# Down projection: the units' second-operand sum moves to an accumulating GpSimd DMA, with the unit pieces reordered and the sum counts changed

A Trainium2 kernel in raw Bass, reviewed for correctness before it was run.

## The reference

~~~python
import jax, jax.numpy as jnp
from jax import lax
import numpy as np
D_MODEL = 2048
BATCH = 1
SEQ = 256
DEPTH = 1
N_ATTN_HEADS = 8
HEAD_DIM = 128
ATTN_WIDTH = N_ATTN_HEADS * HEAD_DIM
POOL_WIDTH = D_MODEL - ATTN_WIDTH
POOL_WINDOWS = (2, 4, 8, 16)
N_POOL_GROUPS = len(POOL_WINDOWS)
POOL_GROUP_DIM = POOL_WIDTH // N_POOL_GROUPS
MIX_WIDTH = ATTN_WIDTH + POOL_WIDTH
IN_PROJ_WIDTH = 3 * ATTN_WIDTH + POOL_WIDTH
MOBA_BLOCK = 256
MOBA_TOPK = 3
Q_CHUNK = 32
ROT_DIM = HEAD_DIM // 4
ROPE_THETA = 500000.0
D_FF = 5632
EPS = 1e-6
NEG_INF = -1e30
MAX_POS_OFFSET = 1024
kernel_name = "hymba_moba_pool_macaron_layer"
def rmsnorm(x, gain):
    xf = x.astype(jnp.float32)
    inv = lax.rsqrt(jnp.mean(xf * xf, axis=-1, keepdims=True) + EPS)
    return (xf * inv * gain.astype(jnp.float32)).astype(x.dtype)
def swiglu(h, w_gate, w_up, w_down):
    return (jax.nn.silu(h @ w_gate) * (h @ w_up)) @ w_down
def partial_rope(x, positions):
    inv_freq = ROPE_THETA ** (-jnp.arange(0, ROT_DIM, 2, dtype=jnp.float32) / ROT_DIM)
    ang = positions.astype(jnp.float32)[:, None, :, None] * inv_freq
    cos, sin = jnp.cos(ang), jnp.sin(ang)
    xr = x[..., :ROT_DIM].astype(jnp.float32)
    x1, x2 = xr[..., :ROT_DIM // 2], xr[..., ROT_DIM // 2:]
    rot = jnp.concatenate([x1 * cos - x2 * sin, x2 * cos + x1 * sin], axis=-1).astype(x.dtype)
    return jnp.concatenate([rot, x[..., ROT_DIM:]], axis=-1)
def moba_attention(q, k, v):
    B, H, S, Dh = q.shape
    nb = -(-S // MOBA_BLOCK)
    s_pad = nb * MOBA_BLOCK
    pad = ((0, 0), (0, 0), (0, s_pad - S), (0, 0))
    kb = jnp.pad(k, pad).reshape(B, H, nb, MOBA_BLOCK, Dh)
    vb = jnp.pad(v, pad).reshape(B, H, nb, MOBA_BLOCK, Dh)
    k_mean = jnp.mean(kb.astype(jnp.float32), axis=3)
    topk = min(MOBA_TOPK, nb)
    scale = HEAD_DIM ** -0.5
    n_chunks = S // Q_CHUNK
    q_chunks = q.reshape(B, H, n_chunks, Q_CHUNK, Dh).transpose(2, 0, 1, 3, 4)
    b_idx = jnp.arange(B)[:, None, None, None]
    h_idx = jnp.arange(H)[None, :, None, None]
    block_ids = jnp.arange(nb)
    def chunk_attn(args):
        c, qc = args
        q_start = c * Q_CHUNK
        qblk = q_start // MOBA_BLOCK
        gate = jnp.einsum('bhqd,bhnd->bhqn', qc.astype(jnp.float32), k_mean)
        gate = jnp.where(block_ids < qblk, gate, NEG_INF)
        _, sel = lax.top_k(gate, topk)
        sel_valid = sel < qblk
        k_sel = kb[b_idx, h_idx, sel]
        v_sel = vb[b_idx, h_idx, sel]
        s_sel = jnp.einsum('bhqd,bhqjpd->bhqjp', qc, k_sel).astype(jnp.float32) * scale
        s_sel = jnp.where(sel_valid[..., None], s_sel, NEG_INF).reshape(B, H, Q_CHUNK, topk * MOBA_BLOCK)
        k_own = lax.dynamic_index_in_dim(kb, qblk, axis=2, keepdims=False)
        v_own = lax.dynamic_index_in_dim(vb, qblk, axis=2, keepdims=False)
        s_own = jnp.einsum('bhqd,bhpd->bhqp', qc, k_own).astype(jnp.float32) * scale
        q_pos = q_start + jnp.arange(Q_CHUNK)
        k_pos = qblk * MOBA_BLOCK + jnp.arange(MOBA_BLOCK)
        s_own = jnp.where(k_pos[None, :] <= q_pos[:, None], s_own, NEG_INF)
        p = jax.nn.softmax(jnp.concatenate([s_sel, s_own], axis=-1), axis=-1)
        p_sel = p[..., :topk * MOBA_BLOCK].reshape(B, H, Q_CHUNK, topk, MOBA_BLOCK).astype(v.dtype)
        p_own = p[..., topk * MOBA_BLOCK:].astype(v.dtype)
        return (jnp.einsum('bhqjp,bhqjpd->bhqd', p_sel, v_sel)
                + jnp.einsum('bhqp,bhpd->bhqd', p_own, v_own))
    out = lax.map(chunk_attn, (jnp.arange(n_chunks), q_chunks))
    return out.transpose(1, 2, 0, 3, 4).reshape(B, H, S, Dh)
def multiscale_pool(u, pool_w, pool_scale):
    B, S, _ = u.shape
    ug = u.reshape(B, S, N_POOL_GROUPS, POOL_GROUP_DIM).astype(jnp.float32)
    csum = jnp.pad(jnp.cumsum(ug, axis=1), ((0, 0), (1, 0), (0, 0), (0, 0)))
    t = jnp.arange(S)
    windows = jnp.array(POOL_WINDOWS, dtype=jnp.int32)
    start = jnp.maximum(t[:, None] + 1 - windows[None, :], 0)
    count = (t[:, None] + 1 - start).astype(jnp.float32)
    g_idx = jnp.arange(N_POOL_GROUPS)[None, :]
    window_sum = csum[:, 1:] - csum[:, start, g_idx]
    pooled = (window_sum / count[None, :, :, None] - ug).astype(u.dtype)
    y = jnp.einsum('bsgc,gcd->bsgd', pooled, pool_w).reshape(B, S, POOL_WIDTH)
    return y * pool_scale
def setup_inputs(seed: int = 0) -> dict:
    key = jax.random.key(seed)
    ks = jax.random.split(key, 20)
    f32 = jnp.float32
    def normal(k, shape, fan_in):
        return jax.random.normal(k, shape, f32) * (fan_in ** -0.5)
    def gain(k, shape):
        return 1.0 + 0.02 * jax.random.normal(k, shape, f32)
    x = jax.random.normal(ks[0], (BATCH, SEQ, D_MODEL), f32)
    offsets = jax.random.randint(ks[1], (BATCH, 1), 0, MAX_POS_OFFSET, dtype=jnp.int32)
    positions = (jnp.arange(SEQ, dtype=jnp.int32)[None, :] + offsets).astype(jnp.int32)
    return {
        "x": x,
        "positions": positions,
        "norm_ffn1": gain(ks[2], (DEPTH, D_MODEL)),
        "w1_gate": normal(ks[3], (DEPTH, D_MODEL, D_FF), D_MODEL),
        "w1_up": normal(ks[4], (DEPTH, D_MODEL, D_FF), D_MODEL),
        "w1_down": normal(ks[5], (DEPTH, D_FF, D_MODEL), D_FF),
        "norm_mix": gain(ks[6], (DEPTH, D_MODEL)),
        "w_in": normal(ks[7], (DEPTH, D_MODEL, IN_PROJ_WIDTH), D_MODEL),
        "pool_w": normal(ks[8], (DEPTH, N_POOL_GROUPS, POOL_GROUP_DIM, POOL_GROUP_DIM), POOL_GROUP_DIM),
        "pool_scale": 1.0 + 0.1 * jax.random.normal(ks[9], (DEPTH, POOL_WIDTH), f32),
        "w_out": normal(ks[10], (DEPTH, MIX_WIDTH, D_MODEL), MIX_WIDTH),
        "norm_ffn2": gain(ks[11], (DEPTH, D_MODEL)),
        "w2_gate": normal(ks[12], (DEPTH, D_MODEL, D_FF), D_MODEL),
        "w2_up": normal(ks[13], (DEPTH, D_MODEL, D_FF), D_MODEL),
        "w2_down": normal(ks[14], (DEPTH, D_FF, D_MODEL), D_FF),
        "norm_final": gain(ks[15], (D_MODEL,)),
    }
def reference(x, positions, norm_ffn1, w1_gate, w1_up, w1_down, norm_mix, w_in, pool_w,
              pool_scale, w_out, norm_ffn2, w2_gate, w2_up, w2_down, norm_final):
    B, S, _ = x.shape
    for l in range(DEPTH):
        x = x + 0.5 * swiglu(rmsnorm(x, norm_ffn1[l]), w1_gate[l], w1_up[l], w1_down[l])
        h = rmsnorm(x, norm_mix[l])
        proj = h @ w_in[l]
        q, k, v, u = jnp.split(proj, [ATTN_WIDTH, 2 * ATTN_WIDTH, 3 * ATTN_WIDTH], axis=-1)
        to_heads = lambda t: t.reshape(B, S, N_ATTN_HEADS, HEAD_DIM).transpose(0, 2, 1, 3)
        q = partial_rope(to_heads(q), positions)
        k = partial_rope(to_heads(k), positions)
        attn = moba_attention(q, k, to_heads(v))
        attn = attn.transpose(0, 2, 1, 3).reshape(B, S, ATTN_WIDTH)
        pooled = multiscale_pool(u, pool_w[l], pool_scale[l])
        x = x + jnp.concatenate([attn, pooled], axis=-1) @ w_out[l]
        x = x + 0.5 * swiglu(rmsnorm(x, norm_ffn2[l]), w2_gate[l], w2_up[l], w2_down[l])
    return rmsnorm(x, norm_final)
_drawn_inputs = setup_inputs
def setup_inputs(seed=0):
    import zlib
    import numpy as np
    out = dict(_drawn_inputs(seed))
    spreads = {}
    factors = {'norm_ffn1': 6.471, 'norm_mix': 5.027, 'norm_ffn2': 8.0, 'norm_final': 2.747}
    for name, (base, spread) in spreads.items():
        noise = np.random.default_rng([zlib.crc32(name.encode()), seed]).standard_normal(out[name].shape)
        drawn = base * np.exp(spread * noise) if base else spread * noise
        out[name] = __import__('jax').numpy.asarray(drawn.astype(out[name].dtype))
    for name, factor in factors.items():
        out[name] = (out[name] * factor).astype(out[name].dtype)
    return out
~~~

## The kernel before

This version passed the check below.

Parts that the change does not touch are left out, as marked.

~~~python
from contextlib import ExitStack
import numpy as np
import concourse.bass as bass
from concourse import mybir
F32 = mybir.dt.float32
F32R = mybir.dt.float32r
I32 = mybir.dt.int32
ALU = mybir.AluOpType
ACT = mybir.ActivationFunctionType
AX_X = mybir.AxisListType.X
P = 128
D = 2048
S = 256
FF = 5632
HEADS = 8
HD = 128
AW = HEADS * HD
WINDOWS = (2, 4, 8, 16)
GROUPS = len(WINDOWS)
ROT = HD // 4
THETA = 500000.0
EPS = 1e-6
MASKED = -1e30
SCALE = HD ** -0.5
KT = D // P
FT = FF // P
SB = 4
QCOLS = SB * P
GATE_SBS = FF // QCOLS
PIECE_K = 2
SB_PIECES = KT // PIECE_K
BY_TILE = 2
TURNED_BY_PE = 6
GATE, UP = 0, 1
FIRST_ORDER = tuple((part, n) for n in range(TURNED_BY_PE) for part in (GATE, UP)) \
    + tuple((part, n) for part in (GATE, UP) for n in range(TURNED_BY_PE, SB_PIECES))
FIRST_GATE_END = 2 * TURNED_BY_PE + 2
FIRST_TURN_AT, FIRST_SQUARES = 6, 3
GROUP_COLS = 2 * P
RAW_SLOTS = 4
SPLIT_SLOTS = 4
TURN = 2 * RAW_SLOTS
PIECE = PIECE_K * QCOLS
ROW_BLOCKS = D // QCOLS
BLOCK_PIECES = FT // PIECE_K
ROW_PIECES = ROW_BLOCKS * BLOCK_PIECES
GATE_TURNS = 2 * GATE_SBS * SB_PIECES // TURN
FFN_TURNS = GATE_TURNS + ROW_PIECES // TURN
MID_TURNS = 12
MID_TURN = FFN_TURNS
MID_PIECES = MID_TURNS * TURN
FAST_SBS = GATE_SBS - 1
PAIRS = 3
ORDER = ("F0", "G8", "G10", "G12", "G14", "F1", "B0", "G6", "B1", "F3", "U6", "T1", "B21", "F2", "T2",
         "T4", "U8", "T3", "U10", "U12", "B22", "U14")
FAST_PIECES = len(ORDER)
GATE_PIECES = (GATE_SBS - FAST_SBS) * 2 * SB_PIECES + FAST_SBS * FAST_PIECES
UNITS = 6
PAIR_CHUNKS = tuple((0, kc) for kc in range(3, 7)) \
    + tuple(chunk for i in range(UNITS)
            for chunk in (("unit", i), *(((0, 2 * i + 7), (0, 2 * i + 8)) if i < 2 else
                                         ((1, 2 * i - 1), (1, 2 * i)))))
ROW_CHUNKS = tuple((nb, kc) for nb in (2, 3) for kc in range(FT // 4))
SECOND_CHUNKS = tuple((2, kc) for kc in range(3, 7)) \
    + tuple(chunk for i in range(UNITS)
            for chunk in (("second", i), (2, i + 7) if i < 4 else (3, i - 1))) \
    + tuple((3, kc) for kc in range(5, FT // 4))
def halves_of(chunks):
    return tuple((c, half) for c in chunks for half in range(2))
UNIT_PARTS = ((0, "F0"), (1, 0), (0, "F1"), (0, "F2"), (1, 1), (0, "F3"))
PAIR_PARTS = halves_of(range(4)) \
    + tuple((c + dc, part) for c in range(4, 4 + 3 * UNITS, 3)
            for dc, part in UNIT_PARTS + ((2, 0), (2, 1)))
ROW_PARTS = halves_of(range(22, 44))
SECOND_PARTS = halves_of(range(22, 26)) \
    + tuple((c + dc, part) for c in range(26, 26 + 2 * UNITS, 2) for dc, part in UNIT_PARTS) \
    + halves_of(range(26 + 2 * UNITS, 44))
DOWN_CHUNKS = (PAIR_CHUNKS + ROW_CHUNKS, PAIR_CHUNKS + SECOND_CHUNKS)
DOWN_PIECES = (PAIR_PARTS + ROW_PARTS, PAIR_PARTS + SECOND_PARTS)
DOWN_COUNT = tuple(len(pieces) for pieces in DOWN_PIECES)
DOWN_LAST = tuple(tuple(max(p for p, piece in enumerate(pieces) if piece[0] == c)
                        for c in range(44)) for pieces in DOWN_PIECES)
PAIR_PIECES = 8 + 8 * UNITS
SECOND_LAST = PAIR_PIECES + 8 + 6 * UNITS
ROW_FORMS_AT = (5, 20, 36)
ROW_LAST_H_AT = 16
ROW_P1_AT = (54, SECOND_LAST - 2)
FOLD_AT = (PAIR_PIECES + 4, SECOND_LAST + 4)
BLOCK_ADDS = ({0: PAIR_PIECES, 1: PAIR_PIECES + 3, 2: PAIR_PIECES + BLOCK_PIECES + 3},
              {0: PAIR_PIECES, 1: PAIR_PIECES + 3, 2: SECOND_LAST + 3})
BLOCK_ENDS = ((PAIR_PIECES - 2, PAIR_PIECES, PAIR_PIECES + BLOCK_PIECES),
              (PAIR_PIECES - 2, PAIR_PIECES, SECOND_LAST))
BLOCK_TURNS_AT = (PAIR_PIECES + 8, PAIR_PIECES + 18, PAIR_PIECES + BLOCK_PIECES + 6)
BLOCK_FEEDS = (PAIR_PIECES + 17, PAIR_PIECES + BLOCK_PIECES + 5, PAIR_PIECES + BLOCK_PIECES + 15)
BLOCK_SQUARES = ((PAIR_PIECES + 9, PAIR_PIECES + 13, PAIR_PIECES + BLOCK_PIECES + 7),
                 (PAIR_PIECES + 9, PAIR_PIECES + 13, SECOND_LAST + 9))
BLOCK_GAINS = (SECOND_LAST + 8, SECOND_LAST + 9, SECOND_LAST + 10)
MID_FIRST = GATE_PIECES + DOWN_COUNT[0]
CHUNK_OF = {"F0": ("g1", 0), "F2": ("u1", 1), "F3": ("g1", 0), "G6": ("g1", 2), "U6": ("u1", 2),
# ... lines 100 to 103 left out
NARROW = ("F2", "B0", "B1")
SLOT_OF = {"g1": 0, "u2": 0, "u1": 1, "u3": 1, "g2": 2, "g0": 2, "g3": 3, "u0": 3}
SECOND = ("g0", "u0", "u2", "u3")
LOADS = (("g1", -6), ("g2", -2), ("u1", -1), ("g3", 0), ("g0", 3), ("u0", 5), ("u2", 10), ("u3", 14))
SUMS = ("t1_far", "t3_far", "t2_far", "t4_far", "t1", "t2", "t4")
SPLIT_BEFORE = {"t1_far": "F0", "t2_far": "F1", "t1": "B1", "t2": "T1", "t4": "B21"}
SUM_FOR = {"F1": "t3_far", "F3": "t4_far", "T1": "t1", "T2": "t2", "T4": "t4"}
# ... lines 111 to 115 left out
ROW_COLS = (0, 2 * AW, AW, QCOLS, AW + QCOLS, 2 * AW + QCOLS)
ROW_BANKS = (4, 6, 0, 2, 6, 0)
ROW_ORDER = tuple((b, kc) for kcs in ((0, 1, 2), (3,)) for b in (Q0, V0) for kc in kcs) \
    + tuple((b, kc) for b in (K0, Q1, K1, V1) for kc in range(4))
ROW_ENDS = (14, 16, 24, 32, 40, 48)
QK_BLOCKS, V_BLOCKS = (Q0, K0, Q1, K1), (V0, V1)
U_PIECES = 4
U_GROUPS = (3, 2, 1, 0)
U_BANKS = (6, 0, 6, 0)
U_READ_AT = tuple(U0 + U_PIECES * (j + 1) + 3 for j in range(GROUPS))
NEAR_AT = {65: 1, 67: 0}
ROTATE_AT = (18, 28, 36, 44)
ROW_AT = 40
W_BANKS = (4, 6, 4, 6)
W0_ORDER = (0, 1, 3, 2)
HEAD_STEP = 3
SCORES_AT, TURN_AT, VALUES_AT = 36, 39, 42
KEYS = ((0, P), (P, 3 * P))
MIX_AT, MIXED_AT = 67, 71
MIX_GROUPS, MIX_BANKS = (2, 3, 0, 1), (6, 0, 0, 2)
MIX_WEIGHTS_AT = (60, 61)
POOLED_AT = {67: (3, 2), 69: (1, 0)}
GATE_BANK, UP_BANK = 0, 2
BY_BLOCK = tuple((part, kc) for blocks in ((0, 1, 2), (3,)) for part in ("gate", "up")
                 for kc in blocks)
DOWN_BANKS = (0, 2, 0, 2)
SQUARE_AT, ADD_AT = 7, 3
TURN_H_AT, TURN_STEPS, SILU_AT = 4, 8, 12
EXCHANGED = 16 * 16
RESTORE_AT = (6, 7, 8, 9)
FORMS_AT = 13
LAST_TURN_AT, LAST_FEED_AT = 4, 12
SQ = 32
TAIL_PIECES = 4
STORED = ((0, S, 1, 0), (QCOLS, 2 * QCOLS, 0, 1), (S, QCOLS, 2, 0), (3 * QCOLS, D, 3, 0),
          (2 * QCOLS, 3 * QCOLS, 0, 2))
SCALED_BY_ACT = (slice(QCOLS, 2 * QCOLS), slice(2 * QCOLS, 3 * QCOLS))
SCALED_BY_DVE = (slice(0, S), slice(S, QCOLS), slice(3 * QCOLS, D))
LAST_HALVES = (slice(3 * QCOLS, 3 * QCOLS + S), slice(3 * QCOLS + S, D))
ROOT_D = float(np.sqrt(D))
EARLY_MEAN_AT = SECOND_LAST + 11
TWO_PI = 2 * np.pi
PI_A = 6.28125
PI_B = float(np.float32(np.round((TWO_PI - PI_A) * 2.0 ** 20) / 2.0 ** 20))
PI_C = float(np.float32(TWO_PI - PI_A - PI_B))
ROUND_MAGIC = 1.5 * 2.0 ** 23
PI_32 = float(np.nextafter(np.float32(np.pi), np.float32(0)))
def layer_kernel(nc, x, positions, norm_ffn1, w1_gate, w1_up, w1_down, norm_mix, w_in, pool_w,
                 pool_scale, w_out, norm_ffn2, w2_gate, w2_up, w2_down, norm_final,
                 c_ident, c_mask, c_ratio, c_freq, out):
    with ExitStack() as ctx:
# ... lines 167 to 239 left out
        x_saved = nc.dram_tensor("x_saved", (S, D), F32, kind="Internal").ap()
        banks = ctx.enter_context(nc.psum_tensor("banks", [P, 8, 512], F32))
        def sem(name):
            return ctx.enter_context(nc.semaphore(name))
# ... lines 244 to 267 left out
        t3_landed = sem("t3_landed")
        x_stored = sem("x_stored")
        x_restored = sem("x_restored")
        whole_act_ready = sem("whole_act_ready")
        form_step = sem("form_step")
        raw_forms_ready = sem("raw_forms_ready")
        forms_hi_ready = sem("forms_hi_ready")
        forms_ready = sem("forms_ready")
        p1_copied = sem("p1_copied")
        row_whole_ready = sem("row_whole_ready")
        row_form_step = sem("row_form_step")
        raw_row_forms_ready = sem("raw_row_forms_ready")
        row_forms_hi_ready = sem("row_forms_hi_ready")
        row_forms_ready = sem("row_forms_ready")
        row_summed = sem("row_summed")
        row_p1_copied = sem("row_p1_copied")
        row_folded = sem("row_folded")
        fold_step = sem("fold_step")
        merged = sem("merged")
        folded = sem("folded")
        h_turned = sem("h_turned")
        h_hi_ready = sem("h_hi_ready")
        h_ready = sem("h_ready")
        block_added = sem("block_added")
        block_squared = sem("block_squared")
        block_gained = sem("block_gained")
        sums_added = sem("sums_added")
        sum_begun = sem("sum_begun")
        last_added = sem("last_added")
        last_squared = sem("last_squared")
        whole_ready = sem("whole_ready")
# ... lines 299 to 350 left out
        W_ADDED = 2 * ROW_BLOCKS
# ... lines 352 to 365 left out
        def fast_split(part, p, shift):
# ... lines 367 to 369 left out
            return part[:, slot, 0:width_of(ORDER[p])]
        def net(f):
            return f["sb"] // GATE_SBS
        def down_raw(f, p):
# ... lines 374 to 381 left out
        def down_split(half, f, p):
# ... lines 383 to 385 left out
            return slot[:, 0:QCOLS] if part == "F2" else slot
        def is_unit(nb):
            return nb in ("unit", "second")
        def unit_count(f, nb, i):
            return UNITS * (net(f) + (nb == "second")) + i
        def folds_before(f, second):
# ... lines 392 to 396 left out
        def _(sp):
            def load(dst, src, first, c, wait=True):
                if wait:
                    sp.wait_ge(lo_ready, first + 2 * c - 2 * RAW_SLOTS + 2)
                sp.dma_start(dst, src).then_inc(raw_landed[c % RAW_SLOTS], 16)
            def load_wide(w, kc, col, first, c, wait=True):
                load(raw[:, c % RAW_SLOTS, :].rearrange("p (t n) -> p t n", n=QCOLS),
                     w[kc * 4 * P:(kc + 1) * 4 * P, bass.ds(col, QCOLS)]
# ... lines 405 to 410 left out
            def load_fast(f, i, shift):
                first = fast_first(f, i)
                for chunk, free in LOADS:
# ... lines 414 to 416 left out
                    sp.dma_start(raw[:, slot, :].rearrange("p (t n) -> p t n", n=QCOLS),
                                 f[part][kc * 4 * P:(kc + 1) * 4 * P, QCOLS:]
                                 [:, bass.ds((i - 1) * QCOLS, QCOLS)]
                                 .rearrange("(t p) n -> p t n", p=P)).then_inc(raw_landed[slot], 16)
            def load_gate_up_by_block(f):
                for c, (part, kc) in enumerate(BY_BLOCK):
                    load_wide(f[part], kc, 0, f["first"], c)
            def load_start():
# ... lines 425 to 428 left out
                def half_chunk(p):
# ... lines 430 to 432 left out
                    sp.dma_start(raw[:, p // 2 % RAW_SLOTS, p % 2 * PIECE:(p % 2 + 1) * PIECE]
                                 .rearrange("p (t n) -> p t n", n=QCOLS),
                                 (w1_gate, w1_up)[part][2 * n * P:2 * (n + 1) * P, 0:QCOLS]
                                 .rearrange("(t p) n -> p t n", p=P))\
                      .then_inc((half_landed, raw_landed)[p % 2][p // 2 % RAW_SLOTS], 16)
                sp.dma_start(ident[:, :], c_ident).then_inc(first_const_landed, 16)
                x_pair(0)
                sp.dma_start(raw[:, 0, 0:QCOLS], w1_gate[0:P, 0:QCOLS]).then_inc(first_tile_landed, 16)
                sp.dma_start(raw[:, 0, QCOLS:PIECE], w1_gate[P:2 * P, 0:QCOLS])\
                  .then_inc(half_landed[0], 16)
# ... lines 443 to 458 left out
            def load_down(f):
                first = f["first"] + GATE_PIECES
                for c, (nb, kc) in enumerate(DOWN_CHUNKS[net(f)]):
# ... lines 462 to 470 left out
                    if c < RAW_SLOTS:
                        sp.wait_ge(lo_ready, first + 2 * c - 2 * RAW_SLOTS + 2)
                    else:
                        sp.wait_ge(lo_ready, first + DOWN_LAST[net(f)][c - RAW_SLOTS] + 1)
# ... lines 475 to 517 left out
        def _(pe):
# ... lines 519 to 696 left out
            def down_rows(f, t, p, nb, kc, half):
                k, pair = 4 * kc + 2 * half, nb < 2 or net(f) == 1
                begin = (12, (FT, 12)[t])[nb % 2] if pair else 0
                return rows_of(t, p % SPLIT_SLOTS, DOWN_BANKS[nb], h, (k, k + 1), begin,
                               FT if pair and nb % 2 == 0 else FT - 1)
            def down(f):
                first, sb, count = f["first"] + GATE_PIECES, f["sb"] + GATE_SBS, DOWN_COUNT[net(f)]
                chunks, pieces, begun = DOWN_CHUNKS[net(f)], DOWN_PIECES[net(f)], set()
                pe.wait_ge(silu_ready, sb)
                for p, (c, part) in enumerate(pieces):
                    nb, kc = chunks[c]
                    if nb == 0:
                        pe.wait_ge(h_ready, f["sb"] + kc + 1)
                    if nb == "unit" and kc == 0 and part == "F2":
                        pe.wait_ge(product_ready, sb)
                    if nb == "unit" and part == "F1":
                        pe.wait_ge(row_forms_ready, len(ROW_FORMS_AT) * net(f) + kc // 2 + 1)
                    if nb == "second" and kc == 0 and part == "F0":
                        pe.wait_ge(row_folded, 8 * (folds_before(f, 0) + 1))
                        pe.wait_ge(block_added, f["added"] + 4)
                    if nb in (2, 3) and nb not in begun:
                        begun.add(nb)
                        pe.wait_ge(block_added, f["added"] + 2 * (nb - 1))
                    pe.wait_ge(lo_ready, first + p + 1)
                    if is_unit(nb):
                        unit_piece(part, kc, p % SPLIT_SLOTS).then_inc(piece_used, 1)
                    elif f["turn"] == 0 or p < count - TAIL_PIECES:
                        for t in range(2):
                            mm = down_rows(f, t, p, nb, kc, part)
                        mm.then_inc(piece_used, 1)
                    else:
# ... lines 728 to 858 left out
        def _(act_e):
            def round_piece(turn, first, p, fresh=False):
                s = p % SPLIT_SLOTS
                if fresh:
                    act_e.wait_ge((half_landed, raw_landed)[p % 2][p // 2 % RAW_SLOTS],
                                  (p // TURN + 1) * 16)
                elif p % 2 == 0:
                    act_e.wait_ge(raw_landed[(p // 2) % RAW_SLOTS], (turn + p // TURN + 1) * 16)
                if not (fresh and p < SPLIT_SLOTS):
                    act_e.wait_ge(piece_used, first + p - SPLIT_SLOTS + 1)
# ... lines 869 to 871 left out
            def round_tile(p, k):
                if p == 0:
                    act_e.wait_ge((first_tile_landed, half_landed[0])[k], 16)
                else:
                    act_e.wait_ge(raw_landed[0], 16)
                off = p * PIECE + k * QCOLS
                act_e.activation(w_hi[:, p, k * QCOLS:(k + 1) * QCOLS], raw[:, 0, off:off + QCOLS],
# ... lines 879 to 964 left out
            def round_fast(turn, first, nth, p, shift):
# ... lines 966 to 971 left out
                else:
                    chunk = CHUNK_OF[name][0]
                    act_e.wait_ge(raw_landed[raw_slot(chunk, shift)],
                                  (turn + (2 if chunk in SECOND else 1)) * 16)
                act_e.activation(fast_split(w_hi, p, shift), fast_raw(name, shift),
# ... lines 977 to 988 left out
            def fast_gate_up(f, i, shift):
                turn, first, fi = f["turn"] + 2 * i, fast_first(f, i), f["sb"] + i
                nth = f["fast"] + i - 1
                for p, name in enumerate(ORDER):
                    round_fast(turn, first, nth, p, shift)
                    if name == COPY_P1_AT:
                        copy_p1(first, fi)
                    if name == ROUND_FAST_AT:
                        round_h(fi - 1, SB * i - SB, turned)
                silu_fast(merges_of(f, i))
            def round_down(turn, f, first, p):
                c, part = DOWN_PIECES[net(f)][p]
                act_e.wait_ge(raw_landed[c % RAW_SLOTS], (turn + c // RAW_SLOTS + 1) * 16)
                act_e.wait_ge(piece_used, first + p - SPLIT_SLOTS + 1)
                if part in ("F1", "F3"):
                    act_e.wait_ge(row_summed, 4 * unit_count(f, *DOWN_CHUNKS[net(f)][c])
                                  + (2 if part == "F1" else 4))
                act_e.activation(down_split(w_hi, f, p), down_raw(f, p),
                                 ACT.Copy).then_inc(hi_ready, 1)
            def round_row_forms(f, n):
                act_e.wait_ge(raw_row_forms_ready, len(ROW_FORMS_AT) * net(f) + n + 1)
                act_e.activation(row_forms[:, 0, :, 2 * n:2 * n + 2, :], raw_row_forms[:, :, :, :],
                                 ACT.Copy).then_inc(row_forms_hi_ready, 1)
            def copy_row_p1(f, first, second):
                last = (1 + 3 * UNITS, 24 + 2 * UNITS)[second]
                act_e.wait_ge(piece_used, first + DOWN_PIECES[net(f)].index((last, "F0")) + 1)
                if second:
                    act_e.wait_ge(block_squared, 2 * ROW_BLOCKS * 3 + 4)
                else:
                    act_e.wait_ge(raw_row_forms_ready, len(ROW_FORMS_AT) * (net(f) + 1))
                act_e.activation(gu[:, 0, :], banks[:, P1_BANK, :],
                                 ACT.Copy).then_inc(row_p1_copied, 1)
            def down(f):
                turn, first = f["turn"] + GATE_TURNS, f["first"] + GATE_PIECES
                sb = f["sb"] + GATE_SBS
                for p in range(DOWN_COUNT[net(f)]):
# ... lines 1025 to 1040 left out
                    if p in BLOCK_SQUARES[net(f)]:
                        nb = BLOCK_SQUARES[net(f)].index(p)
                        act_e.wait_ge(block_added, f["added"] + 2 * nb + 2)
                        act_e.wait_ge(row_folded, 8 * (folds_before(f, nb == 2 and net(f)) + 1))
                        square_block(f["norm"] + 1, nb)
            def last_rows(t):
# ... lines 1047 to 1171 left out
        def _(dve):
            def split_piece(first, p):
# ... lines 1174 to 1176 left out
                dve.tensor_tensor(w_lo[:, s, :], raw[:, (p // 2) % RAW_SLOTS, off:off + PIECE],
                                  w_hi[:, s, :].bitcast(F32), ALU.subtract).then_inc(lo_ready, 1)
            def split_tile(p, k):
                dve.wait_ge((tile_hi_ready, hi_ready)[k], p + 1)
                w, off = slice(k * QCOLS, (k + 1) * QCOLS), p * PIECE + k * QCOLS
                dve.tensor_tensor(w_lo[:, p, w], raw[:, 0, off:off + QCOLS],
                                  w_hi[:, p, w].bitcast(F32),
                                  ALU.subtract).then_inc((tile_lo_ready, lo_ready)[k], 1)
            def feed_pair(norm, k, srcs):
                dve.wait_ge(act_hi_ready, norm * KT + k + 2)
                for j, src in enumerate(srcs):
                    dve.scalar_tensor_tensor(
                        act[:, k + j, S:2 * S], src, gains[:, norm * KT + k + j:norm * KT + k + j + 1],
                        act[:, k + j, 0:S].bitcast(F32), ALU.mult, ALU.subtract).then_inc(act_ready, 1)
            def feed_block(norm, nb, src=x_block):
                for kk in (0, 2):
# ... lines 1193 to 1295 left out
            def make_forms(f):
# ... lines 1297 to 1312 left out
                for near, far, pairs in ((slice(0, 2), slice(2, 4), slice(0, 2)),
# ... lines 1314 to 1319 left out
                    dve.tensor_tensor(s7, a21, a11, ALU.subtract)
                    dve.tensor_tensor(s12, a12, s2, ALU.subtract).then_inc(raw_forms_ready, 1)
            def split_forms(f):
                n = f["fast"] // FAST_SBS + 1
                dve.wait_ge(forms_hi_ready, n)
                dve.wait_ge(raw_forms_ready, 2 * n)
                dve.tensor_tensor(forms[:, 1, :, :, :], raw_forms[:, :, :, :],
                                  forms[:, 0, :, :, :].bitcast(F32),
                                  ALU.subtract).then_inc(forms_ready, 1)
                dve.wait_ge(forms_ready, n)
                dve.memset(folds[:, :, :], 0.0).then_inc(folded, 1)
            def add_sum(name, first, nth, turn, shift):
# ... lines 1332 to 1337 left out
                if name == "t1_far":
                    for c in ("g1", "u1"):
                        dve.wait_ge(raw_landed[raw_slot(c, shift)], (turn + 1) * 16)
                    dst, src = tile(g1, 0), tile(u1, 0)
                elif name == "t3_far":
                    dve.wait_ge(summed, done + 1)
                    dst, src = tile(u1, 0), tile(u1, 1)
                elif name == "t2_far":
                    dve.wait_ge(summed, done + 1)
                    dst, src = tile(g1, 0), tile(u1, 1)
                elif name == "t4_far":
                    dve.wait_ge(summed, done + 3)
                    dst, src = tile(g1, 1), tile(g1, 0)
                elif name == "t1":
                    for c in ("g0", "u0"):
                        dve.wait_ge(raw_landed[raw_slot(c, shift)], (turn + 2) * 16)
                    dst, src = g0[:, low], u0[:, low]
                elif name == "t2":
                    dve.wait_ge(summed, done + 5)
                    dst, src = g0[:, low], u0[:, high]
                else:
                    dve.wait_ge(summed, done + 6)
                    dst, src = g0[:, high], g0[:, low]
                dve.tensor_tensor(dst, dst, src, ALU.add).then_inc(summed, 1)
            def split_fast(first, p, shift):
                dve.wait_ge(hi_ready, first + p + 1)
                dve.tensor_tensor(fast_split(w_lo, p, shift), fast_raw(ORDER[p], shift),
                                  fast_split(w_hi, p, shift).bitcast(F32),
                                  ALU.subtract).then_inc(lo_ready, 1)
            def merge(first, merges):
                dve.wait_ge(piece_used, first)
# ... lines 1369 to 1383 left out
            def fold_v(first, nth):
                dve.wait_ge(piece_used, first + ORDER.index("T2") + 1)
                dve.tensor_tensor(gu[:, 1, :], banks[:, R6_BANK, :], folds[:, 1, :],
                                  ALU.subtract).then_inc(fold_step, 1)
            def fold_v_n5(nth):
                dve.wait_ge(fold_step, 4 * nth + 2)
# ... lines 1390 to 1436 left out
            def split_down(f, first, p):
                dve.wait_ge(hi_ready, first + p + 1)
                dve.tensor_tensor(down_split(w_lo, f, p), down_raw(f, p),
                                  down_split(w_hi, f, p).bitcast(F32),
                                  ALU.subtract).then_inc(lo_ready, 1)
            row_form_steps = [0]
            def make_row_forms(f, n):
# ... lines 1444 to 1449 left out
                dve.wait_ge(h_ready, f["sb"] + n + 1)
                dve.wait_ge(row_forms_ready, done)
                if n == 0:
                    dve.wait_ge(h_squared, f["sb"] + GATE_SBS)
                    dve.wait_ge(piece_used, f["first"] + GATE_PIECES)
                whole = gu[:, :, :].rearrange("p a (b n) -> p (a b) n", n=S)
                dve.tensor_tensor(whole, h[:, tiles, 0:S].bitcast(F32),
                                  h[:, tiles, S:2 * S].bitcast(F32),
                                  ALU.add).then_inc(row_whole_ready, 1)
                dve.wait_ge(row_whole_ready, done + 1)
                pairs = gu[:, :, :].rearrange("p i (k t n) -> p i k t n", k=2, t=2)
                a11, a21 = (pairs[:, :, 0, t, :] for t in range(2))
                a12, a22 = (pairs[:, :, 1, t, :] for t in range(2))
                s5, s7, s2, s12 = (raw_row_forms[:, m, :, :] for m in range(4))
                stepped(dve.tensor_tensor(s5, a21, a22, ALU.subtract))
                stepped(dve.tensor_tensor(s2, a11, s5, ALU.subtract))
                stepped(dve.tensor_tensor(s7, a21, a11, ALU.subtract))
                dve.tensor_tensor(s12, a12, s2, ALU.subtract).then_inc(raw_row_forms_ready, 1)
            def split_row_forms(f, n):
                done = len(ROW_FORMS_AT) * net(f) + n
                dve.wait_ge(row_forms_hi_ready, done + 1)
                dve.wait_ge(raw_row_forms_ready, done + 1)
                dve.tensor_tensor(row_forms[:, 1, :, 2 * n:2 * n + 2, :], raw_row_forms[:, :, :, :],
                                  row_forms[:, 0, :, 2 * n:2 * n + 2, :].bitcast(F32),
                                  ALU.subtract).then_inc(row_forms_ready, 1)
            def add_row_sums(f, first, p):
                c, part = DOWN_PIECES[net(f)][p]
                done = 4 * unit_count(f, *DOWN_CHUNKS[net(f)][c])
                w11, w12, w21, w22 = (raw[:, c % RAW_SLOTS, n * QCOLS:(n + 1) * QCOLS]
                                      for n in range(4))
                dve.wait_ge(lo_ready, first + p + 1)
                if part == "F0":
                    dve.tensor_tensor(w11, w11, w12, ALU.add).then_inc(row_summed, 1)
                    dve.wait_ge(row_summed, done + 1)
                    dve.tensor_tensor(w12, w12, w22, ALU.add).then_inc(row_summed, 1)
                else:
                    dve.wait_ge(row_summed, done + 2)
                    dve.tensor_tensor(w11, w11, w22, ALU.add).then_inc(row_summed, 1)
                    dve.wait_ge(row_summed, done + 3)
                    dve.tensor_tensor(w21, w21, w11, ALU.add).then_inc(row_summed, 1)
            def fold_rows(f, n, second):
                done = 8 * folds_before(f, second) + 2 * n
                rows = [[xr[:, t, nb * QCOLS:(nb + 1) * QCOLS]
                         for nb in (2 * second, 2 * second + 1)] for t in range(2)]
                low, high = gu[:, 0, :], gu[:, 1, :]
                def add_half(row, part, weight):
                    return dve.scalar_tensor_tensor(row, part, weight, row, ALU.mult, ALU.add)
                dve.wait_ge(block_added, f["added"] + 4 + 2 * second)
                dve.wait_ge(row_folded, done)
                if n == 0:
                    dve.wait_ge(row_p1_copied, folds_before(f, second) + 1)
                    add_half(rows[0][0], low, 0.5).then_inc(row_folded, 1)
                    dve.wait_ge(row_folded, done + 1)
                    dve.tensor_tensor(low, banks[:, R6_BANK, :], low,
                                      ALU.subtract).then_inc(row_folded, 1)
                elif n == 1:
                    dve.tensor_tensor(high, banks[:, N5_BANK, :], low,
                                      ALU.add).then_inc(row_folded, 1)
                    dve.wait_ge(row_folded, done + 1)
                    dve.tensor_tensor(low, banks[:, N7_BANK, :], low,
                                      ALU.add).then_inc(row_folded, 1)
                elif n == 2:
                    add_half(rows[0][1], high, 0.5).then_inc(row_folded, 1)
                    add_half(rows[1][0], low, -0.5).then_inc(row_folded, 1)
                else:
                    dve.tensor_tensor(high, banks[:, N7_BANK, :], high,
                                      ALU.add).then_inc(row_folded, 1)
                    dve.wait_ge(row_folded, done + 1)
                    add_half(rows[1][1], high, 0.5).then_inc(row_folded, 1)
            def down(f):
                first, sb = f["first"] + GATE_PIECES, f["sb"] + GATE_SBS
                for p, (c, part) in enumerate(DOWN_PIECES[net(f)]):
                    split_down(f, first, p)
                    if p == ADD_AT:
                        merge(first, merges_of(f, GATE_SBS))
                        merged_product(sb - 1, merges_of(f, GATE_SBS))
                    if p == TURN_H_AT:
                        square_h(sb - 1)
                    if part in ("F0", "F1"):
                        add_row_sums(f, first, p)
                    if p in ROW_FORMS_AT:
                        make_row_forms(f, ROW_FORMS_AT.index(p))
                    if p - 3 in ROW_FORMS_AT:
                        split_row_forms(f, ROW_FORMS_AT.index(p - 3))
                    if p == ROW_LAST_H_AT + 1:
                        split_h(sb - 1, FT - SB, last_turned)
                    for nb, at_piece in BLOCK_ADDS[net(f)].items():
                        if p == at_piece:
                            dve.wait_ge(x_restored, (net(f) + 1) * 16 * len(RESTORE_AT))
                            add_block(nb, DOWN_BANKS[nb], 0.5, first + BLOCK_ENDS[net(f)][nb])
                    for second in range(1 + net(f)):
                        if 0 <= p - FOLD_AT[second] < 4:
                            fold_rows(f, p - FOLD_AT[second], second)
                    if f["turn"] == 0:
# ... lines 1544 to 1654 left out
            def near_window(g):
# ... lines 1656 to 1673 left out
                dve.scalar_tensor_tensor(own, cur, 1.0 / WINDOWS[g], own, ALU.mult,
                                         ALU.subtract).then_inc(pooled_lo_groups, 1)
            def middle():
                for p in range(MID_PIECES):
# ... lines 1678 to 1744 left out
                    if (p - VALUES_AT - 5) % HEAD_STEP == 0 and 0 <= hd < HEADS:
                        dve.wait_ge(attn_hi_ready, hd + 1)
                        dve.tensor_tensor(h[:, hd, S:2 * S], banks[:, 3, 0:S],
                                          h[:, hd, 0:S].bitcast(F32),
                                          ALU.subtract).then_inc(attn_ready, 1)
                    if p in MIX_WEIGHTS_AT:
                        n = MIX_WEIGHTS_AT.index(p)
                        gs = slice(2 * n, 2 * n + 2)
                        dve.wait_ge(mix_hi_ready, n + 1)
                        dve.tensor_tensor(mix_lo[:, gs, :, :], pool_w_sb[:, gs, :, :],
                                          mix_hi[:, gs, :, :].bitcast(F32),
                                          ALU.subtract).then_inc(mix_lo_ready, 1)
                    if p in POOLED_AT:
                        for j, g in enumerate(POOLED_AT[p]):
                            dve.wait_ge(pooled_hi_ready, (1 if g >= 2 else 3) + j)
                            dve.tensor_tensor(pooled[:, 2 * g:2 * g + 2, S:2 * S],
                                              u[:, 2 * g:2 * g + 2, :],
                                              pooled[:, 2 * g:2 * g + 2, 0:S].bitcast(F32),
                                              ALU.subtract).then_inc(pooled_lo_ready, 1)
                    if p == MIXED_AT:
                        for j, g in enumerate(MIX_GROUPS):
                            for db in range(2):
                                k = 2 * g + db
                                dve.wait_ge(pool_mix_hi, 2 * j + db + 1)
                                dve.scalar_tensor_tensor(
                                    h[:, HEADS + k, S:2 * S], mixed_sums(g, db),
                                    gains[:, 3 * KT + k:3 * KT + k + 1],
                                    h[:, HEADS + k, 0:S].bitcast(F32), ALU.mult,
                                    ALU.subtract).then_inc(pool_mix_ready, 1)
                    if p >= W0 + 8:
                        nb = (p - W0) // 8
# ... lines 1776 to 1798 left out
        def _(pool):
            def far_windows():
                n = [0]
                def step(ins):
                    n[0] += 1
                    ins.then_inc(pool_step, 1)
                    pool.wait_ge(pool_step, n[0])
                for g in (3, 2):
                    pool.wait_ge(u_ready, U_GROUPS.index(g) + 1)
                    own = u[:, 2 * g:2 * g + 2, :]
                    cur = own
# ... lines 1810 to 1819 left out
                    step(pool.tensor_scalar(cur, cur, 1.0 / WINDOWS[g], None, ALU.mult))
                    pool.tensor_tensor(own, cur, own, ALU.subtract).then_inc(pooled_hi_groups, 1)
            def exchange(n, dst):
                pool.wait_ge(h_squared, n + 1)
                for q in range(SB):
                    for c in range(SB):
# ... lines 1826 to 1828 left out
                                     .rearrange("p (t k) j -> p t (k j)", k=SB)).then_inc(h_turned, 16)
            for f in ffns:
                if f["turn"]:
                    pool.wait_ge(block_added, f["added"])
                    pool.dma_start(x_saved.rearrange("(t p) n -> p t n", p=P),
                                   xr[:, :, :]).then_inc(x_stored, 16)
                for i in range(1, GATE_SBS):
                    exchange(f["sb"] + i - 1, turned)
                    slot = raw_slot("u0", 0 if i % 2 else 2)
                    pool.wait_ge(summed, len(SUMS) * (f["fast"] + i - 1) + SUMS.index("t1") + 1)
                    pool.dma_start(raw[:, slot, 0:PIECE].rearrange("p (t n) -> p t n", n=QCOLS),
                                   f["up"][2 * P:4 * P, i * QCOLS:(i + 1) * QCOLS]
                                   .rearrange("(t p) n -> p t n", p=P),
                                   accum_op=ALU.add).then_inc(t3_landed, 16)
                exchange(f["sb"] + GATE_SBS - 1, last_turned)
                if f["turn"] == 0:
                    pool.wait_ge(qk_ready, 4)
                    far_windows()
TRIG_STEPS = 11
QK_TILES = (0, HEADS, SB, HEADS + SB)
_INS = ["x", "positions", "norm_ffn1", "w1_gate", "w1_up", "w1_down", "norm_mix", "w_in", "pool_w",
        "pool_scale", "w_out", "norm_ffn2", "w2_gate", "w2_up", "w2_down", "norm_final"]
_DROP_LEAD = {"x", "w1_gate", "w1_up", "w1_down", "w_in", "pool_w", "w_out", "w2_gate", "w2_up",
              "w2_down"}
def shape_constants():
    q = np.arange(P)[:, None]
    k = np.arange(S)[None, :]
    mask = np.concatenate([np.where(k <= q + t * P, 0.0, MASKED) for t in range(2)], axis=1)
    t = np.arange(16)
    ratio = np.concatenate([w / np.minimum(t + 1, w) for w in WINDOWS])
    freq = THETA ** (-np.arange(0, ROT, 2, dtype=np.float64) / ROT)
# ... lines 1860 to 1869 left out
def kernel(**inputs):
# ... lines 1871 to 1877 left out
    for name, a in named.items():
        arrays[f"in_{name}"] = a
        ap = nc.dram_tensor(f"in_{name}", a.shape, _mybir.dt.from_np(a.dtype),
                            kind="ExternalInput").ap()
        args[name] = ap[0] if name in _DROP_LEAD else ap
    o = nc.dram_tensor("out_0", (1, S, D), _mybir.dt.float32, kind="ExternalOutput").ap()
# ... lines 1884 to 1888 left out
~~~

## The change

Each seven-product unit of the down projection needs the weight sums w11+w12, w12+w22, w11+w12+w22 and w21+w11+w12+w22. The change takes w12+w22 off the Vector engine: GpSimd re-reads w22 from DRAM and accumulates it into w12's place once the chunk has landed. The Vector engine then forms the three-term and four-term sums for "F3", and recovers w11+w12 for "F1" by subtracting w22. To suit this, "F3" now precedes "F1", and each unit takes three Vector operations instead of four.

~~~diff
--- before.py
+++ after.py
@@ -66,9 +66,9 @@
             for chunk in (("second", i), (2, i + 7) if i < 4 else (3, i - 1))) \
     + tuple((3, kc) for kc in range(5, FT // 4))
 def halves_of(chunks):
     return tuple((c, half) for c in chunks for half in range(2))
-UNIT_PARTS = ((0, "F0"), (1, 0), (0, "F1"), (0, "F2"), (1, 1), (0, "F3"))
+UNIT_PARTS = ((0, "F0"), (1, 0), (0, "F3"), (0, "F2"), (1, 1), (0, "F1"))
 PAIR_PARTS = halves_of(range(4)) \
     + tuple((c + dc, part) for c in range(4, 4 + 3 * UNITS, 3)
             for dc, part in UNIT_PARTS + ((2, 0), (2, 1)))
 ROW_PARTS = halves_of(range(22, 44))
@@ -279,8 +279,9 @@
         raw_row_forms_ready = sem("raw_row_forms_ready")
         row_forms_hi_ready = sem("row_forms_hi_ready")
         row_forms_ready = sem("row_forms_ready")
         row_summed = sem("row_summed")
+        row_t3_landed = sem("row_t3_landed")
         row_p1_copied = sem("row_p1_copied")
         row_folded = sem("row_folded")
         fold_step = sem("fold_step")
         merged = sem("merged")
@@ -708,9 +709,9 @@
                     if nb == 0:
                         pe.wait_ge(h_ready, f["sb"] + kc + 1)
                     if nb == "unit" and kc == 0 and part == "F2":
                         pe.wait_ge(product_ready, sb)
-                    if nb == "unit" and part == "F1":
+                    if nb == "unit" and part == "F3":
                         pe.wait_ge(row_forms_ready, len(ROW_FORMS_AT) * net(f) + kc // 2 + 1)
                     if nb == "second" and kc == 0 and part == "F0":
                         pe.wait_ge(row_folded, 8 * (folds_before(f, 0) + 1))
                         pe.wait_ge(block_added, f["added"] + 4)
@@ -1000,10 +1001,10 @@
                 c, part = DOWN_PIECES[net(f)][p]
                 act_e.wait_ge(raw_landed[c % RAW_SLOTS], (turn + c // RAW_SLOTS + 1) * 16)
                 act_e.wait_ge(piece_used, first + p - SPLIT_SLOTS + 1)
                 if part in ("F1", "F3"):
-                    act_e.wait_ge(row_summed, 4 * unit_count(f, *DOWN_CHUNKS[net(f)][c])
-                                  + (2 if part == "F1" else 4))
+                    act_e.wait_ge(row_summed, 3 * unit_count(f, *DOWN_CHUNKS[net(f)][c])
+                                  + (3 if part == "F1" else 2))
                 act_e.activation(down_split(w_hi, f, p), down_raw(f, p),
                                  ACT.Copy).then_inc(hi_ready, 1)
             def round_row_forms(f, n):
                 act_e.wait_ge(raw_row_forms_ready, len(ROW_FORMS_AT) * net(f) + n + 1)
@@ -1473,21 +1474,21 @@
                                   row_forms[:, 0, :, 2 * n:2 * n + 2, :].bitcast(F32),
                                   ALU.subtract).then_inc(row_forms_ready, 1)
             def add_row_sums(f, first, p):
                 c, part = DOWN_PIECES[net(f)][p]
-                done = 4 * unit_count(f, *DOWN_CHUNKS[net(f)][c])
+                unit = unit_count(f, *DOWN_CHUNKS[net(f)][c])
+                done = 3 * unit
                 w11, w12, w21, w22 = (raw[:, c % RAW_SLOTS, n * QCOLS:(n + 1) * QCOLS]
                                       for n in range(4))
                 dve.wait_ge(lo_ready, first + p + 1)
                 if part == "F0":
+                    dve.wait_ge(row_t3_landed, 16 * (unit + 1))
                     dve.tensor_tensor(w11, w11, w12, ALU.add).then_inc(row_summed, 1)
                     dve.wait_ge(row_summed, done + 1)
-                    dve.tensor_tensor(w12, w12, w22, ALU.add).then_inc(row_summed, 1)
+                    dve.tensor_tensor(w21, w21, w11, ALU.add).then_inc(row_summed, 1)
                 else:
                     dve.wait_ge(row_summed, done + 2)
-                    dve.tensor_tensor(w11, w11, w22, ALU.add).then_inc(row_summed, 1)
-                    dve.wait_ge(row_summed, done + 3)
-                    dve.tensor_tensor(w21, w21, w11, ALU.add).then_inc(row_summed, 1)
+                    dve.tensor_tensor(w11, w11, w22, ALU.subtract).then_inc(row_summed, 1)
             def fold_rows(f, n, second):
                 done = 8 * folds_before(f, second) + 2 * n
                 rows = [[xr[:, t, nb * QCOLS:(nb + 1) * QCOLS]
                          for nb in (2 * second, 2 * second + 1)] for t in range(2)]
@@ -1524,9 +1525,9 @@
                         merge(first, merges_of(f, GATE_SBS))
                         merged_product(sb - 1, merges_of(f, GATE_SBS))
                     if p == TURN_H_AT:
                         square_h(sb - 1)
-                    if part in ("F0", "F1"):
+                    if part in ("F0", "F3"):
                         add_row_sums(f, first, p)
                     if p in ROW_FORMS_AT:
                         make_row_forms(f, ROW_FORMS_AT.index(p))
                     if p - 3 in ROW_FORMS_AT:
@@ -1840,8 +1841,16 @@
                                    f["up"][2 * P:4 * P, i * QCOLS:(i + 1) * QCOLS]
                                    .rearrange("(t p) n -> p t n", p=P),
                                    accum_op=ALU.add).then_inc(t3_landed, 16)
                 exchange(f["sb"] + GATE_SBS - 1, last_turned)
+                for c, (nb, kc) in enumerate(DOWN_CHUNKS[net(f)]):
+                    if is_unit(nb):
+                        col = QCOLS if nb == "unit" else 3 * QCOLS
+                        pool.wait_ge(raw_landed[c % RAW_SLOTS],
+                                     (f["turn"] + GATE_TURNS + c // RAW_SLOTS + 1) * 16)
+                        pool.dma_start(raw[:, c % RAW_SLOTS, QCOLS:2 * QCOLS],
+                                       f["down"][(2 * kc + 1) * P:(2 * kc + 2) * P, col:col + QCOLS],
+                                       accum_op=ALU.add).then_inc(row_t3_landed, 16)
                 if f["turn"] == 0:
                     pool.wait_ge(qk_ready, 4)
                     far_windows()
 TRIG_STEPS = 11
~~~

## The check

The check is the build for the chip, then a run in the instruction-level simulator with its race detector on. The run must end, and the outputs must be finite and agree with the reference within bounds. The ways it can end:

A. it passes
B. a data race: two accesses to the same memory (SBUF, PSUM or DRAM) that nothing orders, a PSUM bank conflict among them
C. a semaphore race: a wait that different increments can meet, or an increment or clear that is not ordered with a wait and can change what the wait sees
D. deadlock or hang: instructions wait on each other for ever, whether the build finds the cycle, the simulator stops, or the run times out
E. NaN or inf turns up in an output or on the way
F. wrong values: finite, but they differ from the reference by more than the check allows
G. a read of memory that was never written or still holds another tile's data, or an access out of bounds
H. the build refuses the kernel: no space, an operand or instruction that the hardware rules do not allow, or a check of the builder such as low-precision accumulation
I. the chip stops the program with an error

## The review, before the run

**Algebra and source.** After the DMA, w12 holds w12+w22. The "F0" step makes w11 = w11+w12+w22 and w21 = w21+w11+w12+w22. The "F3" step subtracts w22, leaving w11+w12. These are the old operands up to fp32 rounding. Unit kc covers k tiles 2kc and 2kc+1, as the pairing in `make_row_forms` shows. So rows `(2*kc+1)*P` and column `QCOLS` or `3*QCOLS` are w22.

**`row_summed`.** There are three increments per unit: two at "F0", one at "F3". ACT waits for `3*unit+2` at "F3" and `3*unit+3` at "F1". DVE waits for done+1 and done+2 between its dependent adds. `lo_ready` at `first + p + 1` closes the write-after-read on w11 and w21. Safe.

**PE order and banks.** "F3" stands at the third position, where "F1" was, and the `row_forms_ready` wait moved with it. "F3" now precedes the `product_ready` wait at "F2". Its R6 write still follows the merge: `make_row_forms` n=0 waits on `h_squared`, which comes after the merged product. The fold equations imply one product per unit-only bank, so start flags should not depend on the order. In the last pair unit "F3" is p=50 and "F1" p=53, inside `BLOCK_ENDS` of 54 and 56. In the last second unit "F1" is p=99, inside 100. Safe.

**Raw slot.** The accumulate follows the chunk's load through `raw_landed`, with the same turn arithmetic as ACT. "F0" must hold w11 and w21, so it does not touch w12. The slot's reload waits on `DOWN_LAST`, which is still the sixth position, now "F1". That comes after DVE's wait on the DMA. Safe if the completion wait identifies the right DMA.

**Deadlock.** At p=8 DVE waits for the first accumulate. Pool reaches it after an exchange released by `square_h` at p=4. Chunk 4's load needs only p=1. No cycle.

**`row_t3_landed` (least trust).** All 18 accumulates increment one semaphore, and DVE waits for `16 * (unit + 1)`. That wait identifies DMA `unit` only if DMA `unit+1` cannot be outstanding at the same time.

- Unit 0 is chunk 4, with "F0" at p=8. Unit 1 is chunk 7.
- SP loads chunk 7 once chunk 3's last split, p=7, is done: `lo_ready >= first + 8`. That is before DVE's wait for 16 at p=8.
- Pool does not wait for its own first accumulate. After issuing it, Pool waits only on `raw_landed[3]` for chunk 7, then issues the second.
- So both DMAs can be in flight while DVE waits for 16, and increments from the second can fill that count.
- The pattern repeats. Chunk 10 is released by p=15, while unit 1's "F0" is p=16. Among the second units, chunk 30 is released by p=69, while unit 13's "F0" is p=70.

The Trainium skill's "DMA: Bandwidth & Descriptors" says that two DMAs in flight on one semaphore let a wait pass before the earlier has landed, and that sharing a queue does not order completion. It asks for one semaphore per in-flight slot.

The older visible code keeps to that. `raw_landed` is per slot, `half_landed` and `first_tile_landed` separate parts of one slot, and `x_restored` is waited on in total. Each `t3_landed` DMA is held back by a `summed` count of its own iteration.

Actual timing probably keeps consecutive accumulates apart, since several chunk loads lie between them. A detector that follows ordering rather than timing would still object. Two alternating semaphores would suffice, as would a Pool wait on the previous "F0" sum.

**Other.** Accumulating from GpSimd, fp32 to fp32, is already used for `t3_landed`. Numerics cost two extra roundings, on w11+w12.

A 27%, B 8%, C 56%, D 2%, E 1%, F 3%, G 1%, H 2%, I 0%.

Forecast: C.

## The result

The version failed with a semaphore race.

~~~text
SemaphoreRace: DVE (I-8678) waits for semaphore $152 row_t3_landed >= 16, which can be met by Pool (I-10930) (incremented it to 16) and also by Pool (I-10932) (incremented it to 32): on hardware the wait may pass after either.
~~~

## The repair

A later version passed the same check. Against the failing version:

~~~diff
--- before.py
+++ after.py
@@ -274,19 +274,19 @@
         forms_hi_ready = sem("forms_hi_ready")
         forms_ready = sem("forms_ready")
         p1_copied = sem("p1_copied")
         row_whole_ready = sem("row_whole_ready")
         row_form_step = sem("row_form_step")
         raw_row_forms_ready = sem("raw_row_forms_ready")
         row_forms_hi_ready = sem("row_forms_hi_ready")
         row_forms_ready = sem("row_forms_ready")
         row_summed = sem("row_summed")
-        row_t3_landed = sem("row_t3_landed")
+        row_t3_landed = [sem(f"row_t3_landed{j}") for j in range(2)]
         row_p1_copied = sem("row_p1_copied")
         row_folded = sem("row_folded")
         fold_step = sem("fold_step")
         merged = sem("merged")
         folded = sem("folded")
         h_turned = sem("h_turned")
         h_hi_ready = sem("h_hi_ready")
         h_ready = sem("h_ready")
         block_added = sem("block_added")
@@ -1475,19 +1475,19 @@
                                   ALU.subtract).then_inc(row_forms_ready, 1)
             def add_row_sums(f, first, p):
                 c, part = DOWN_PIECES[net(f)][p]
                 unit = unit_count(f, *DOWN_CHUNKS[net(f)][c])
                 done = 3 * unit
                 w11, w12, w21, w22 = (raw[:, c % RAW_SLOTS, n * QCOLS:(n + 1) * QCOLS]
                                       for n in range(4))
                 dve.wait_ge(lo_ready, first + p + 1)
                 if part == "F0":
-                    dve.wait_ge(row_t3_landed, 16 * (unit + 1))
+                    dve.wait_ge(row_t3_landed[unit % 2], 16 * (unit // 2 + 1))
                     dve.tensor_tensor(w11, w11, w12, ALU.add).then_inc(row_summed, 1)
                     dve.wait_ge(row_summed, done + 1)
                     dve.tensor_tensor(w21, w21, w11, ALU.add).then_inc(row_summed, 1)
                 else:
                     dve.wait_ge(row_summed, done + 2)
                     dve.tensor_tensor(w11, w11, w22, ALU.subtract).then_inc(row_summed, 1)
             def fold_rows(f, n, second):
                 done = 8 * folds_before(f, second) + 2 * n
                 rows = [[xr[:, t, nb * QCOLS:(nb + 1) * QCOLS]
@@ -1843,19 +1843,20 @@
                                    accum_op=ALU.add).then_inc(t3_landed, 16)
                 exchange(f["sb"] + GATE_SBS - 1, last_turned)
                 for c, (nb, kc) in enumerate(DOWN_CHUNKS[net(f)]):
                     if is_unit(nb):
                         col = QCOLS if nb == "unit" else 3 * QCOLS
                         pool.wait_ge(raw_landed[c % RAW_SLOTS],
                                      (f["turn"] + GATE_TURNS + c // RAW_SLOTS + 1) * 16)
                         pool.dma_start(raw[:, c % RAW_SLOTS, QCOLS:2 * QCOLS],
                                        f["down"][(2 * kc + 1) * P:(2 * kc + 2) * P, col:col + QCOLS],
-                                       accum_op=ALU.add).then_inc(row_t3_landed, 16)
+                                       accum_op=ALU.add)\
+                            .then_inc(row_t3_landed[unit_count(f, nb, kc) % 2], 16)
                 if f["turn"] == 0:
                     pool.wait_ge(qk_ready, 4)
                     far_windows()
 TRIG_STEPS = 11
 QK_TILES = (0, HEADS, SB, HEADS + SB)
 _INS = ["x", "positions", "norm_ffn1", "w1_gate", "w1_up", "w1_down", "norm_mix", "w_in", "pool_w",
         "pool_scale", "w_out", "norm_ffn2", "w2_gate", "w2_up", "w2_down", "norm_final"]
 _DROP_LEAD = {"x", "w1_gate", "w1_up", "w1_down", "w_in", "pool_w", "w_out", "w2_gate", "w2_up",
               "w2_down"}
~~~

## Why

**The fault.** Every accumulating DMA of the down projection raises the same semaphore, `accum_op=ALU.add).then_inc(row_t3_landed, 16)`. DVE tells the DMAs apart only by the total, `dve.wait_ge(row_t3_landed, 16 * (unit + 1))`. That works only if the DMA of unit+1 cannot be issued before the current unit's DMA has landed, for instance because it is held until DVE has passed its wait. Within the pair part and within the second part, nothing in the printed code imposes that.

**The order of events.** The wait for `>= 16` is the wait of unit 0, because `16 * (unit + 1)` gives 16 only there.

- Unit 0 is chunk 4. Its "F0" is piece 8, after the eight half pieces of chunks 0 to 3.
- Unit 1 is chunk 7. Its load into slot 3 waits for `lo_ready, first + DOWN_LAST[net(f)][c - RAW_SLOTS] + 1`. Chunk 3 ends at piece 7, so the value is `first + 8`.
- DVE supplies that value with its split of piece 7. Its wait for unit 0 comes only after the split of piece 8.
- Before the second accumulate, Pool waits on `raw_landed[c % RAW_SLOTS]` for chunk 7 and on nothing DVE does after its wait. Pool does not wait for its own first accumulate either.

Both DMAs may therefore be outstanding while DVE waits for 16. The tool names Pool (I-10930), which takes the semaphore to 16, and Pool (I-10932), which takes it to 32. By those counts they are the first and second accumulates.

Later units have the same gap inside each part. In the pair part, unit i has "F0" at piece 8i+8, while the chunk of the next unit of that part is released after piece 8i+7. In the second part, chunk 28 (unit 13) is released after piece 61, ahead of unit 12's "F0" at piece 64. The tool message names the first case alone and does not report these.

**The repair.** Two semaphores alternate by unit parity: Pool increments `row_t3_landed[unit_count(f, nb, kc) % 2]`, and DVE waits for `16 * (unit // 2 + 1)` on `row_t3_landed[unit % 2]`. The array declaration supplies the pair. These are the only lines that changed, so they are what removed the error.

Two are enough because unit+2 really is held back:

- In the pair part, the chunk of unit i+2 is loaded only after chunk 6+3i has been split. That chunk's last piece is 8i+15, later in DVE's order than the wait at piece 8i+8.
- In the second part, chunk 30 (unit 14) needs piece 69, after unit 12's wait at piece 64. Chunk 32 (unit 15) needs piece 75, after unit 13's wait at piece 70. Units 16 and 17 follow the same pattern.
- Across the join, unit 12's chunk 26 needs piece 57 and unit 13's chunk 28 needs piece 61. Both come after the pair part's last wait, at piece 48. The second down projection's chunks wait for `lo_ready` counts that DVE reaches after the first projection's last wait.

Each semaphore thus has one DMA outstanding against one wait. This is a cure and not a silencing: the count now identifies the DMA.

The reordered `UNIT_PARTS`, the `row_summed` counts and the moved `row_forms_ready` wait are unchanged in the version that passed. They had no part in the failure.

**Not settled.** No run shows whether the simulated sums were actually wrong. A Pool wait on the previous unit's "F0" sum would also order the DMAs, at the cost of some overlap (not run).

## On a chip

It could do harm on a chip: DVE could read `w12` before `w22` has been added throughout, which would give wrong weight sums without an error. The Trainium skill's "DMA: Bandwidth & Descriptors" says that a DMA's 16 increments come from engines that finish independently, and that two DMAs in flight on one semaphore can let a wait pass early. No chip run is shown, and the loads between consecutive accumulates may make the overlap rare.

## The review in hindsight

The review named the cause and chose the right letter. The deciding step was to compare the release of chunk 7 with the wait it threatens: "SP loads chunk 7 once chunk 3's last split, p=7, is done: `lo_ready >= first + 8`. That is before DVE's wait for 16 at p=8." It then checked that Pool had no other gate before the second DMA. It also set its remark that timing probably keeps the DMAs apart against the fact that nothing orders them.

Its suggested fix of two alternating semaphores is the repair that passed, though it did not work out why two are enough.

One claim rested on inference: "“F0” must hold w11 and w21, so it does not touch w12." The body of `down_raw` is left out, and Pool may write `w12` before "F0" is read. The repaired version kept that order and passed, which supports the claim.

## What to carry to other kernels

When work moves from an engine to a DMA, ask of each cumulative wait on its semaphore whether the next DMA can be issued before that wait has passed. Find what releases the next DMA and place it against the wait in the waiting engine's program order; here the release came with the split of piece 7 and the wait stood after the split of piece 8. If k DMAs can be outstanding against a wait that has to identify one of them and is not for their total, either hold the next DMA back until the earlier one has landed, for instance until the wait has passed, or use k semaphores in turn, and show that DMA n+k is held back until DMA n has landed, for instance until wait n has passed. Issuing the DMAs from one queue does not order their completion.
